# A change to a kernel

A Trainium2 kernel in raw Bass. Each change is traced through the code before it is run; then its result is given, and at the end why.

## The inputs

From the reference program:

~~~python
D_MODEL = 1024
BATCH = 1
SEQ = 128
DEPTH = 2
DEC_BATCH = 1
DEC_SEQ = 128
PAST_LEN = 128
GRID_W = 64
MIX_WIDTH = D_MODEL
DA_HEADS = 4
DA_QK = 64
DA_V = 2 * DA_QK
DA_WIDTH = DA_HEADS * DA_V
NA_HEADS = 4
NA_DIM = 64
NA_WIDTH = NA_HEADS * NA_DIM
NA_ROWS = 8
NA_COLS = 16
NA_QBLOCK = 16
NA_KBAND = 2 * NA_COLS
POOL_WINDOWS = (2, 4, 8, 16)
POOL_CH = 64
POOL_WIDTH = len(POOL_WINDOWS) * POOL_CH
IN_COLS = 3 * DA_WIDTH + 3 * NA_WIDTH + POOL_WIDTH
ROPE_THETA = 10000.0
Q_BLOCK = 128
N_EXPERTS = 64
TOP_K = 8
N_GROUPS = 8
TOPK_GROUPS = 4
EXPERT_DIM = 256
SHARED_DIM = 256
ROUTED_SCALE = 2.5
EPS = 1e-6
NEG = -1e30
kernel_name = 'hybrid_diffattn_natten_pool_moe_prefix_step'
_drawn_inputs = setup_inputs
def setup_inputs(seed: int = 0) -> dict:
    key = jax.random.key(seed)
    ks = iter(jax.random.split(key, 40))
    D = D_MODEL
    def nrm(shape, s):
        return jax.random.normal(next(ks), shape, jnp.float32) * s
    return {
        'x_prompt': nrm((BATCH, SEQ, D), 1.0),
        'x_sample': nrm((DEC_BATCH, DEC_SEQ, D), 1.0),
        'cache_diff_k': nrm((DEC_BATCH, DEPTH, PAST_LEN, DA_HEADS, 2 * DA_QK), 1.0),
        'cache_diff_v': nrm((DEC_BATCH, DEPTH, PAST_LEN, DA_HEADS, DA_V), 1.0),
        'cache_na_k': nrm((DEC_BATCH, DEPTH, PAST_LEN, NA_HEADS, NA_DIM), 1.0),
        'cache_na_v': nrm((DEC_BATCH, DEPTH, PAST_LEN, NA_HEADS, NA_DIM), 1.0),
        'c': nrm((DEC_BATCH, D), 1.0),
        'c_ctx': nrm((D,), 1.0),
        'w_ada': nrm((DEPTH, D, 6 * D), 0.5 * D ** -0.5),
        'b_ada': nrm((DEPTH, 6 * D), 0.02),
        'g_pre_mix': 1.0 + nrm((DEPTH, D), 0.02),
        'g_post_mix': 1.0 + nrm((DEPTH, D), 0.02),
        'g_pre_ffn': 1.0 + nrm((DEPTH, D), 0.02),
        'g_post_ffn': 1.0 + nrm((DEPTH, D), 0.02),
        'w_in': nrm((DEPTH, D, IN_COLS), D ** -0.5),
        'w_out': nrm((DEPTH, MIX_WIDTH, D), MIX_WIDTH ** -0.5),
        'diff_lambda': nrm((DEPTH, 4, DA_QK), 0.1),
        'g_diff': 1.0 + nrm((DEPTH, DA_V), 0.02),
        'na_bias': nrm((DEPTH, NA_HEADS, 2 * NA_ROWS - 1, 2 * NA_COLS - 1), 0.1),
        'pool_w': nrm((DEPTH, len(POOL_WINDOWS), POOL_CH, POOL_CH), POOL_CH ** -0.5),
        'pool_scale': 1.0 + nrm((DEPTH, POOL_WIDTH), 0.02),
        'w_router': nrm((DEPTH, D, N_EXPERTS), D ** -0.5),
        'b_router': nrm((DEPTH, N_EXPERTS), 0.01),
        'w_gate': nrm((DEPTH, N_EXPERTS, D, EXPERT_DIM), D ** -0.5),
        'w_up': nrm((DEPTH, N_EXPERTS, D, EXPERT_DIM), D ** -0.5),
        'w_down': nrm((DEPTH, N_EXPERTS, EXPERT_DIM, D), EXPERT_DIM ** -0.5),
        'ws_gate': nrm((DEPTH, D, SHARED_DIM), D ** -0.5),
        'ws_up': nrm((DEPTH, D, SHARED_DIM), D ** -0.5),
        'ws_down': nrm((DEPTH, SHARED_DIM, D), SHARED_DIM ** -0.5),
    }
def setup_inputs(seed=0):
    import zlib
    import numpy as np
    out = dict(_drawn_inputs(seed))
    spreads = {}
    factors = {'g_post_ffn': 3.71, 'na_bias': 5.89, 'pool_scale': 3.372}
    for name, (base, spread) in spreads.items():
        noise = np.random.default_rng([zlib.crc32(name.encode()), seed]).standard_normal(out[name].shape)
        drawn = base * np.exp(spread * noise) if base else spread * noise
        out[name] = __import__('jax').numpy.asarray(drawn.astype(out[name].dtype))
    for name, factor in factors.items():
        out[name] = (out[name] * factor).astype(out[name].dtype)
    return out
~~~

## The kernel

This version passes the check below. Parts that the changes do not touch are left out, as marked.

~~~python
import math
from contextlib import ExitStack
import numpy as np
import concourse.bass as bass
from concourse import mybir
D = 1024
DEPTH = 2
T = 128
NG = 2
PAST = 128
P = 128
KT = D // P
DA_H, DA_QK, DA_V = 4, 64, 128
DA_W = DA_H * DA_V
NA_H, NA_DIM = 4, 64
NA_W = NA_H * NA_DIM
NA_ROWS, NA_COLS, GRID_W = 8, 16, 64
WINDOWS = (2, 4, 8, 16)
POOL_CH = 64
IN_COLS = 3 * DA_W + 3 * NA_W + len(WINDOWS) * POOL_CH
NA_AT = 3 * DA_W
POOL_AT = NA_AT + 3 * NA_W
N_EXP, F = 64, 256
FT = F // P
N_EXP_GROUPS, TOP_GROUPS = 8, 4
ROUTED_SCALE = 2.5
EPS = 1e-6
NEG = -1e30
HALF = 512
SLOTS = 64
PAIRS = N_EXP // 2
ROUNDS = NG * T // SLOTS
VISITS = PAIRS * ROUNDS
NULL = VISITS
BIG = 3e38
ADA = 6
ITEM = 12288
GU, DN = 4096, 8192
BLOCK, RING = 4096, 6
QUARTER = D // 4
BCAST = NG * 4
EARLY = 2
ADA_IN_ATTENTION = (((2, 1), (2, 1)), ((1, 0), (1, 0)))
ADA_AFTER_OUT = (1, 1)
def ada_order(layer):
    out = [("ada", layer, i, a) for i in range(3 if layer else EARLY, ADA) for a in range(2)]
    if layer + 1 < DEPTH:
        out += [("ada", layer + 1, i, a) for i in range(3) for a in range(2)]
    return out
def blocks_before_experts(layer):
    first = [("ada", 0, i, a) for i in range(EARLY) for a in range(2)] if layer == 0 else []
    ada = ada_order(layer)
    n = len(ada) - 2 * ADA_AFTER_OUT[layer]
    assert n == 2 * sum(sum(g) for g in ADA_IN_ATTENTION[layer])
    def split(name, parts):
        return [b for k in range(parts) for b in ((name, k), ("hi", name, k))]
    return first + [("spare", 0), ("spare", 1)] + split("in", 5) + ada[:n] + split("out", 2) + ada[n:] + [("shared_gu",), ("shared_dn",)]
STATIC = [blocks_before_experts(l) for l in range(DEPTH)]
FIRST_BLOCK = [sum(len(b) for b in STATIC[:l]) for l in range(DEPTH)]
SPLIT = [(l, b[1:]) for l, blocks in enumerate(STATIC) for b in blocks if b[0] == "hi"]
VECTORS = [b for blocks in STATIC for b in blocks if b[0] == "ada"]
PAIR_AT = [(FIRST_BLOCK[l] + len(STATIC[l])) % RING for l in range(DEPTH)]
assert all(p % 3 == 0 for p in PAIR_AT)
def const_layout():
    at, where = 0, {}
    for name, n in (("ident", P), ("cos", 64), ("sin", 32), ("band", 4 * P), ("before", 64),
                    ("slot", SLOTS), ("row", 1), ("visit", VISITS), ("earlier", P), ("minus_half", 4)):
        where[name] = (at, n)
        at += n
    return where, at
def program(nc, io):
    f32, f32r, bf16, i32 = mybir.dt.float32, mybir.dt.float32r, mybir.dt.bfloat16, mybir.dt.int32
    ALU, ACT, AX = mybir.AluOpType, mybir.ActivationFunctionType, mybir.AxisListType
# ... lines 74 to 76 left out
    def sb(name, shape, dt=f32, at=None):
        size = int(np.prod(shape[1:])) * (2 if dt == bf16 else 4)
        size = (size + 31) // 32 * 32
        start = cursor[0] if at is None else at
        if at is None:
            cursor[0] += size
        assert start + size <= 229344, (name, start + size)
        return nc.alloc_sbuf_tensor_at(name, shape, dt, offset=start)
    W = sb("weights", [P, 2 * ITEM])
# ... lines 86 to 112 left out
    U = sb("U", [P, NG, IN_COLS])
# ... lines 114 to 131 left out
    def comb_of(g):
        K = T * (1 + g)
        return U[:, g, 0:DA_H * K].rearrange("p (h k) -> p h k", h=DA_H)
# ... lines 135 to 147 left out
    RK = sb("slot_of", [P, NG, 2 * (VISITS + 1)])
# ... lines 149 to 180 left out
    C = {k: const[:, a:a + n] for k, (a, n) in where.items()}
    ident = C["ident"]
    ctx = ExitStack()
    with ctx:
        PS = ctx.enter_context(nc.psum_tensor("PS", [P, 8, HALF], f32))
        def sem(name):
            return ctx.enter_context(nc.semaphore(name))
# ... lines 188 to 214 left out
        LOOP = ("picked", "ga_mm", "xg_a", "xg_d", "gu_mm", "silu_done", "hid_done", "ht_mm", "hidT_done",
                "put_mm", "slots_done", "down_mm", "yhi_done", "ylo_done", "sc_mm",
                "gu_in0", "gu_in1", "dn_in0", "dn_in1")
        L = [{n: sem(f"{n}_{l}") for n in LOOP} for l in range(DEPTH)]
        block = ctx.enter_context(nc.Block())
        def rows(w):
            return w.rearrange("(p j) n -> p (j n)", p=P)
        def pair_at(l, buf):
            return (PAIR_AT[l] + 3 * buf) % RING * BLOCK
        def use_block(engine, layer, what):
            k = next(FIRST_BLOCK[l] + b.index(what) for l, b in enumerate(STATIC) if what in b and layer in (None, l))
            at = ring_of(k)
            engine.wait_ge(block_in[at], 16 * loads_of(k))
            return W[:, at * BLOCK:(at + 1) * BLOCK]
        def ring_of(k):
            return k % RING
        def loads_of(k):
            every = [b for layer in STATIC for b in layer]
            return sum({"shared_gu": 2, "hi": 0, "spare": 0}.get(every[m][0], 1) for m in range(k % RING, k + 1, RING))
# ... lines 234 to 251 left out
        def split_block(l, name, part):
            m = SPLIT.index((l, (name, part)))
            k = FIRST_BLOCK[l] + STATIC[l].index((name, part))
            at, hi = ring_of(k) * BLOCK, ring_of(k + 1) * BLOCK
            return m, k, W[:, at:at + BLOCK], Wr[:, at:at + BLOCK], Wr[:, hi:hi + BLOCK]
        def load_pair(sp, l, buf, expert, names=("w_gate", "w_up", "w_down")):
            at = pair_at(l, buf)
            gu = W[:, at:at + 2 * GU].rearrange("p (e g n) -> p e g n", e=2, g=2)
            dn = W[:, at + DN:at + ITEM].rearrange("p (e n) -> p e n", e=2)
            for name in names:
                dst, done = {"w_gate": (gu[:, :, 0, :], "gu_in"), "w_up": (gu[:, :, 1, :], "gu_in"), "w_down": (dn, "dn_in")}[name]
                src = io[name][l, bass.ds(expert, 2), :, :].rearrange("e (p j) n -> p e (j n)", p=P)
                sp.dma_start(dst, src).then_inc(L[l][f"{done}{buf}"], 16)
        @block.sync
        def _(sp):
            sp.dma_start(c_in[:, 0, :], io["c_ctx"].rearrange("(p j) -> p j", p=P)).then_inc(c_loaded, 16)
            sp.dma_start(c_in[:, 1, :], io["c"][0, :].rearrange("(p j) -> p j", p=P)).then_inc(c_loaded, 16)
            for l in range(DEPTH):
                for m, what in enumerate(STATIC[l]):
                    k = FIRST_BLOCK[l] + m
                    at = ring_of(k)
# ... lines 273 to 280 left out
                    def cols(name, layer, a, n):
                        return io[name][layer].rearrange("(p j) n -> p j n", p=P)[:, :, a:a + n]
# ... lines 283 to 293 left out
                    each = dst.shape[1] // len(src)
                    for n, from_ in enumerate(src):
                        to = dst[:, n * each:(n + 1) * each].rearrange("p (j n) -> p j n", n=from_.shape[2])
                        sp.dma_start(to, from_).then_inc(block_in[at], 16)
# ... lines 298 to 309 left out
                with sp.Fori(2, count, 2) as i:
                    for b in range(2):
# ... lines 312 to 318 left out
                        load_pair(sp, l, b, expert, ("w_down",))
            for g, name in enumerate(("y_prompt", "y_sample")):
                sp.wait_ge(resid, NG * (2 * DEPTH - 1) + g + 1)
                sp.dma_start(io[name][0], x[:, g, :]).then_inc(y_out, 16)
# ... lines 323 to 327 left out
            def idle():
                if broadcasts[0]:
                    pool.wait_ge(bcast, broadcasts[0])
                if steps[0]:
                    pool.wait_ge(pool_step, steps[0])
            def step(ins):
                ins.then_inc(pool_step, 1)
                steps[0] += 1
            def broadcast(part, k):
                idle()
                for g in range(NG):
                    for q in range(4):
                        nc.gpsimd.partition_broadcast(mb[:, k, g, q * QUARTER:(q + 1) * QUARTER],
                                                      modv[32 * q:32 * q + 1, 3 * part + k, g, :]).then_inc(bcast, 1)
                        broadcasts[0] += 1
            def root(q):
                idle()
                for g in range(NG):
                    pool.wait_ge(squares, NG * q + g + 1)
                    step(nc.gpsimd.tensor_scalar(rstd[:, g:g + 1], ss[:, g:g + 1], EPS, None, ALU.add))
                    pool.wait_ge(pool_step, steps[0])
                    nc.gpsimd.tensor_tensor(rstd[:, g:g + 1], rstd[:, g:g + 1], C["minus_half"][:, 0:1], ALU.pow).then_inc(rstd_ready, 1)
                pool.wait_ge(rstd_ready, NG * (q + 1))
            def root_of_heads(n):
                idle()
                pool.wait_ge(oa_ms, n)
                nc.gpsimd.tensor_tensor(rstd[:, 4:8], rstd[:, 4:8], C["minus_half"], ALU.pow).then_inc(oa_rstd, 1)
                pool.wait_ge(oa_rstd, n)
# ... lines 356 to 363 left out
                def small(dst, src):
                    pool.dma_start(dst, src).then_inc(small_in, 16)
# ... lines 366 to 427 left out
        def _(pe):
            mm = nc.tensor.matmul
            def transpose_rows(g, banks):
                for j in range(KT):
                    src = h[:, g, :].rearrange("t (p j) -> t j p", j=KT)[:, j, :]
                    last = nc.tensor.transpose(PS[:, banks + j // 4, (j % 4) * P:(j % 4 + 1) * P], src, ident)
                last.then_inc(tr_mm, 1)
            def hT_wait(r, g):
                pe.wait_ge(hT_a, NG * r + g + 1)
                pe.wait_ge(hT_d, NG * r + g + 1)
            def attention(l, g):
                n = NG * l + g + 1
                K = T * (1 + g)
# ... lines 441 to 455 left out
                for hh in range(DA_H):
                    for m in range(2):
# ... lines 458 to 460 left out
                        else:
                            bank, col = 3 + 2 * m + hh // 2, (hh % 2) * K
                            mm(PS[:, bank, col:col + T], qkT[r0:r0 + 64, hh, :], qkT[r0:r0 + 64, 4 + hh, :], start=True, stop=True)
                            last = mm(PS[:, bank, col + T:col + K], qkT[r0:r0 + 64, hh, :], cacheT[r0:r0 + 64, hh, :], start=True, stop=True)
                last.then_inc(sd_mm, 1)
                for w in range(4):
# ... lines 467 to 470 left out
                def other_scores():
                    for hh in range(NA_H // 2):
                        for par in range(2):
                            r0 = 64 * par
                            col = hh * K
                            last = mm(PS[:, 5 + par, col:col + T], qkT[r0:r0 + 64, 8 + hh, :], qkT[r0:r0 + 64, 10 + hh, :], start=True, stop=True)
                            if g:
                                last = mm(PS[:, 5 + par, col + T:col + K], qkT[r0:r0 + 64, 8 + hh, :], cacheT[r0:r0 + 64, 4 + hh, :], start=True, stop=True)
                    last.then_inc(ns_mm, 1)
# ... lines 480 to 541 left out
            last_in = {}
            def modulate(halves, bank):
                if bank in last_in:
                    pe.wait_ge(mod_ready, last_in[bank])
                started[0] += 1
                last_in[bank] = started[0]
                for what in halves:
                    w = use_block(pe, None, what).rearrange("p (j n) -> p j n", n=D)
                    for j in range(4):
                        for q in range(4):
                            jj = 4 * what[3] + j
                            last = mm(PS[32 * q:32 * q + 32, bank, 0:QUARTER], cb[:, jj, :, :].rearrange("p g c -> p (g c)"),
                                      w[:, j, q * QUARTER:(q + 1) * QUARTER], start=jj == 0, stop=jj == KT - 1,
                                      tile_position=(0, 32 * q))
                    last.then_inc(ada_mm, 1)
            def modulation(l, n, banks):
                for k in range(n):
                    modulate([pending[l].pop(0) for _ in range(2)], banks[k])
# ... lines 560 to 562 left out
            for l in range(DEPTH):
                S = L[l]
# ... lines 565 to 578 left out
                pe.wait_ge(small_in, 160 * (l + 1))
                for k in range(6):
                    src = cdk[:, k * P:(k + 1) * P] if k < 4 else cnk[:, (k - 4) * P:(k - 3) * P]
                    last = nc.tensor.transpose(PS[:, 6 + k // 4, (k % 4) * P:(k % 4 + 1) * P], src, ident)
                last.then_inc(ct_mm, 1)
                pe.wait_ge(ct_ready, l + 1)
                attention(l, 0)
                attention(l, 1)
                for g in range(NG):
                    pe.wait_ge(cat_done, NG * l + g + 1)
                    transpose_rows(g, 2 * g)
                for n in range(2):
                    split_product(l, "out", n, 3 * l + 1, [5 + n, 3 + n], wo_mm)
                modulation(l, ADA_AFTER_OUT[l], (7,))
                assert not pending[l]
                for g in range(NG):
                    pe.wait_ge(h_ready, NG * (2 * l + 1) + g + 1)
                    transpose_rows(g, 2 * g)
                hT_wait(3 * l + 2, 1)
                pe.wait_ge(router_in, 32 * (l + 1))
                pe.wait_ge(mod_ready, started[0])
                for g in range(NG):
                    for j in range(KT):
                        last = mm(PS[:, 7, g * N_EXP:(g + 1) * N_EXP], hT[:, j, g, :], wr[:, j, :], start=j == 0, stop=j == KT - 1)
                last.then_inc(rlog_mm, 1)
                wsg = use_block(pe, l, ("shared_gu",)).rearrange("p (g j n) -> p g j n", g=2, j=KT)
                for g in range(NG):
                    for j in range(KT):
                        last = mm(PS[:, 4 + g, :].rearrange("p (a n) -> p a n", a=2), hT[:, j, g, :], wsg[:, :, j, :],
                                  start=j == 0, stop=j == KT - 1)
                    last.then_inc(sh_mm, 1)
                    if g == 0:
                        pe.wait_ge(mask_ready, l + 1)
                        mm(PS[:, 7, 128:192], earlier[:, :], maskb[:, 0, :], start=True, stop=True)
                        mm(PS[:, 7, 192:256], earlier[:, :], maskb[:, 1, :], start=True, stop=False)
                        mm(PS[:, 7, 192:256], ones[:, :], maskb[:, 0, :], start=False, stop=True)
                        mm(PS[:, 7, 256:320], ones[:, :], maskb[:, 0, :], start=True, stop=False)
                        mm(PS[:, 7, 256:320], ones[:, :], maskb[:, 1, :], start=False, stop=True).then_inc(rank_mm, 1)
                pe.wait_ge(sh_hid, NG * (l + 1))
                for g in range(NG):
                    for j in range(FT):
                        src = shid[:, g, :].rearrange("t (p j) -> t j p", j=FT)[:, j, :]
                        last = nc.tensor.transpose(PS[:, 6, (2 * g + j) * P:(2 * g + j + 1) * P], src, ident)
                last.then_inc(sht_mm, 1)
                pe.wait_ge(item_ready, l + 1)
                mm(PS[0:1, 7, 320:448], item[:, 0:1], ident, start=True, stop=True).then_inc(item_mm, 1)
                pe.wait_ge(shT_ready, l + 1)
                wsd = use_block(pe, l, ("shared_dn",))
                for g in range(NG):
                    for n in range(2):
                        for j in range(FT):
                            last = mm(PS[:, 2 * g + n, :], shT[:, g, j, :],
                                      wsd[:, j * D + n * HALF:j * D + (n + 1) * HALF],
                                      start=j == 0, stop=j == FT - 1, skip_group_check=True)
                last.then_inc(shd_mm, 1)
                def gather(u, half):
                    for j in range(4):
                        jj = 4 * half + j
                        for g in range(NG):
                            for part in range(3):
                                last = mm(PS[:, 5, j * P:(j + 1) * P], x3[:, g, part, jj, :], pick[:, u % 2, g, 0:P],
                                          start=(g, part) == (0, 0), stop=(g, part) == (1, 2), skip_group_check=True)
                    last.then_inc(S["ga_mm"], 1)
                def scatter_prep(u):
                    for g in range(NG):
                        nc.tensor.transpose(PS[:, 6, 64 * g:64 * (g + 1)].bitcast(bf16), pick[:, u % 2, g, 0:P], ident16[:, :])
                    for g in range(NG):
                        last = mm(PS[:, 6, 128:134], pick[:, u % 2, g, 0:P], pick[:, u % 2, g, P:P + 6],
                                  start=g == 0, stop=g == NG - 1, skip_group_check=True)
                    last.then_inc(S["put_mm"], 1)
                def scatter(u):
                    for g in range(NG):
                        for part, y in enumerate((yhi, ylo)):
                            for n in range(2):
                                last = mm(PS[:, 2 * g + n, :], put[:, u % 2, g * T:(g + 1) * T], y[:, n * HALF:(n + 1) * HALF],
                                          start=False, stop=False, skip_group_check=True)
                    last.then_inc(S["sc_mm"], 1)
                def gate_up(b, js):
                    w = W[:, pair_at(l, b):pair_at(l, b) + 2 * GU].rearrange("p (e g j n) -> p e g j n", e=2, g=2, j=KT)
                    for j in js:
                        for e in range(2):
                            last = mm(PS[64 * e:64 * e + 64, 4, :].rearrange("p (a n) -> p a n", a=2),
                                      xgT[:, b, j, 64 * e:64 * e + 64], w[:, e, :, j, :],
                                      start=j == 0, stop=j == KT - 1, skip_group_check=True)
                    return last
                def visit(i, b):
                    pe.wait_ge(S[f"gu_in{b}"], i * 16 + 32)
                    pe.wait_ge(S["xg_a"], i + (b + 1))
                    pe.wait_ge(S["xg_d"], i + (b + 1))
                    pe.wait_ge(S["ylo_done"], i * 2 + (2 * b + 2))
                    gate_up(b, range(4))
                    pe.wait_ge(S["xg_a"], i + (b + 2))
                    gather(b + 1, 1)
                    gate_up(b, range(4, KT)).then_inc(S["gu_mm"], 1)
                    pe.wait_ge(S["slots_done"], i + (b + 1))
                    scatter(b + 1)
                    scatter_prep(b + 1)
                    pe.wait_ge(S["hid_done"], i + (b + 1))
                    for j in range(FT):
                        src = hid[:, :].rearrange("t (p j) -> t j p", j=FT)[:, j, :]
                        last = nc.tensor.transpose(PS[:, 7, j * P:(j + 1) * P], src, ident)
                    last.then_inc(S["ht_mm"], 1)
                    pe.wait_ge(S["hidT_done"], i + (b + 1))
                    pe.wait_ge(S["slots_done"], i + (b + 2))
                    pe.wait_ge(S[f"dn_in{b}"], i * 8 + 16)
                    w = W[:, pair_at(l, b) + DN:pair_at(l, b) + ITEM].rearrange("p (e j n) -> p e j n", e=2, j=FT)
                    for n, bank in enumerate((6, 4)):
                        for j in range(FT):
                            for e in range(2):
                                last = mm(PS[64 * e:64 * e + 64, bank, :], hidT[:, j, 64 * e:64 * e + 64],
                                          w[:, e, j, n * HALF:(n + 1) * HALF], start=j == 0, stop=j == FT - 1,
                                          skip_group_check=True)
                        last.then_inc(S["down_mm"], 1)
                    pe.wait_ge(S["picked"], i + (b + 3))
                    pe.wait_ge(S["xg_d"], i + (b + 2))
                    gather(b, 0)
                pe.wait_ge(x3_ready, NG * (l + 1))
                pe.wait_ge(table_ready, l + 1)
                pe.wait_ge(shT_ready, l + 1)
                count = pe.value_load(n_visits[0:1, 0:1], min_val=PAIRS, max_val=VISITS)
                pe.wait_ge(S["picked"], 1)
                gather(0, 0)
                scatter_prep(0)
                pe.wait_ge(S["xg_a"], 1)
                gather(0, 1)
                pe.wait_ge(S["picked"], 2)
                pe.wait_ge(S["xg_d"], 1)
                gather(1, 0)
                with pe.Fori(0, count, 2) as i:
                    for b in range(2):
                        visit(i, b)
                pe.wait_ge(S["ylo_done"], count * 2 + 2)
                scatter(1)
                pe.wait_ge(S["sc_mm"], count + 1)
                mm(PS[0:1, 7, 0:1], ident[:, 0:1], ident[:, 0:1], start=True, stop=True).then_inc(acc_done, 1)
        @block.scalar
        def _(act):
            run = nc.scalar.activation
            def rows_out(r):
                for g in range(NG):
                    act.wait_ge(tr_mm, NG * r + g + 1)
                    run(hT[:, 0:4, g, :], PS[:, 2 * g, :].rearrange("p (j t) -> p j t", j=4), ACT.Copy).then_inc(hT_a, 1)
            def high_rows(r):
                for g in range(NG):
                    act.wait_ge(tr_mm, NG * r + g + 1)
                    for b in range(2):
                        last = run(hThi[:, 4 * b:4 * b + 4, g, :], PS[:, 2 * g + b, :].rearrange("p (j t) -> p j t", j=4), ACT.Copy)
                    last.then_inc(hT_a, 1)
            def high_weights(l, name, part):
                m, k, w, _, hi = split_block(l, name, part)
                if k + 1 - RING >= FIRST_BLOCK[l]:
                    block_done(act, k + 1 - RING)
                act.wait_ge(block_in[ring_of(k)], 16 * loads_of(k))
                run(hi, w, ACT.Copy).then_inc(w_high, 1)
            def norm_squares(src, ready=None, count=0):
                for g in range(NG):
                    if ready is not None:
                        act.wait_ge(ready, count + g + 1)
                    run(h[:, g, :], src(g), ACT.Square, scale=D ** -0.5, accum_out=ss[:, g:g + 1]).then_inc(squares, 1)
            def attention(l, g):
                n = NG * l + g + 1
                K, nb = T * (1 + g), 1 + g
                act.wait_ge(qk_mm, n)
                run(qkT[:, 0:4, :], PS[:, 0, :].rearrange("p (k t) -> p k t", k=4), ACT.Copy)
                run(qkT[:, 8:12, :], PS[:, 2, :].rearrange("p (k t) -> p k t", k=4), ACT.Copy).then_inc(qk_a, 1)
                act.wait_ge(pt_mm, n)
                run(pooledT, PS[:, 2, 0:256].rearrange("p (w t) -> p w t", w=2), ACT.Copy).then_inc(pt_ready, 1)
                act.wait_ge(sd_max, n)
                if g == 0:
                    act.wait_ge(rope_done, l + 1)
                for k in range(8):
                    src = PS[:, 3 + k // 4, (k % 4) * K:(k % 4 + 1) * K] if g == 0 else PS[:, 3 + k // 2, (k % 2) * K:(k % 2 + 1) * K]
                    last = run(probs[:, k, 0:K], src, ACT.Exp, bias=nm[:, k:k + 1], scale=DA_QK ** -0.5, accum_out=rs[:, k:k + 1])
                last.then_inc(sd_exp, 1)
                act.wait_ge(wt_mm, n)
                run(wT[:, 0:4, :], PS[:, 0, :].rearrange("p (k t) -> p k t", k=4), ACT.Copy).then_inc(wt_a, 1)
                act.wait_ge(ns_max, n)
                for k in range(NA_H):
                    src = PS[:, 5 + k // 2, (k % 2) * K:(k % 2 + 1) * K]
                    last = run(probs[:, k, 0:K], src, ACT.Exp, bias=nm[:, k:k + 1],
                               scale=NA_DIM ** -0.5 if g == 0 else 1.0, accum_out=rs[:, k:k + 1])
                last.then_inc(ns_exp, 1)
                act.wait_ge(pv_mm, n)
                run(sq, PS[:, 2, :], ACT.Square).then_inc(oa_sq, 1)
                act.wait_ge(nwt_mm, n)
                run(wT[:, 0:4, :], PS[:, 3, :].rearrange("p (k t) -> p k t", k=4), ACT.Copy).then_inc(nwt_a, 1)
            act.wait_ge(c_loaded, 32)
            run(silu_c[:, :, :], c_in[:, :, :], ACT.Silu).then_inc(c_silu, 1)
            for l in range(DEPTH):
                S = L[l]
                if l == 0:
                    act.wait_ge(x_in, 32)
                    norm_squares(lambda g: x[:, g, :])
                else:
                    norm_squares(lambda g: x[:, g, :], resid, NG * (2 * l - 1))
                high_weights(l, "in", 0)
                high_rows(3 * l)
                high_weights(l, "in", 1)
                act.wait_ge(lam_e_in, l + 1)
                run(nlam[:, 2:4], nlam[:, 2:4], ACT.Exp).then_inc(lam_e, 1)
                for n in range(5):
                    act.wait_ge(u_mm, 10 * l + 2 * n + 1)
                    run(U[:, 0, n * HALF:(n + 1) * HALF], PS[:, (4 + 2 * n) % 8, :], ACT.Copy).then_inc(u_a, 1)
                    if n < 3:
                        high_weights(l, "in", n + 2)
                act.wait_ge(ct_mm, l + 1)
                run(cacheT[:, 0:4, :], PS[:, 6, :].rearrange("p (k t) -> p k t", k=4), ACT.Copy)
                run(cacheT[:, 4:6, :], PS[:, 7, 0:256].rearrange("p (k t) -> p k t", k=2), ACT.Copy).then_inc(ct_ready, 1)
                attention(l, 0)
                attention(l, 1)
                high_weights(l, "out", 0)
                high_rows(3 * l + 1)
                high_weights(l, "out", 1)
                act.wait_ge(wo_mm, 2 * NG * (l + 1))
                norm_squares(lambda g: PS[:, 5 - 2 * g:7 - 2 * g, :].rearrange("p a n -> p (a n)"))
                norm_squares(lambda g: x[:, g, :], resid, 2 * NG * l)
                rows_out(3 * l + 2)
                act.wait_ge(rlog_mm, l + 1)
                run(s_[:, :, :], PS[:, 7, 0:NG * N_EXP].rearrange("p (g e) -> p g e", g=NG), ACT.Sigmoid).then_inc(s_ready, 1)
                act.wait_ge(kv_out, 64 * (l + 1))
                for g in range(NG):
                    run(x3[:, g, 0, :, :], h[:, g, :].rearrange("t (p j) -> t j p", j=KT), ACT.Copy).then_inc(x_hi, 1)
                for g in range(NG):
                    act.wait_ge(sh_mm, NG * l + g + 1)
                    run(ssilu[:, g, :], PS[:, 4 + g, 0:F], ACT.Sigmoid).then_inc(sh_silu, 1)
                for g in range(NG):
                    act.wait_ge(x_rest, NG * l + g + 1)
                    run(x3[:, g, 1, :, :], h[:, g, :].rearrange("t (p j) -> t j p", j=KT), ACT.Copy).then_inc(x_mid, 1)
                act.wait_ge(sht_mm, l + 1)
                run(shT[:, :, :, :], PS[:, 6, :].rearrange("p (g j t) -> p g j t", g=NG, j=FT), ACT.Copy).then_inc(shT_ready, 1)
                def gathered(b, half):
                    return xgT[:, b, 4 * half:4 * half + 4, :], PS[:, 5, :].rearrange("p (j s) -> p j s", j=4)
                act.wait_ge(table_ready, l + 1)
                run(silu[:, 0:P], ident, ACT.Silu).then_inc(act_step, 1)
                act.wait_ge(act_step, l + 1)
                count = act.value_load(n_visits[0:1, 0:1], min_val=PAIRS, max_val=VISITS)
                act.wait_ge(S["ga_mm"], 1)
                run(*gathered(0, 0), ACT.Copy).then_inc(S["xg_a"], 1)
                act.wait_ge(S["ga_mm"], 3)
                run(*gathered(1, 0), ACT.Copy).then_inc(S["xg_a"], 1)
                with act.Fori(0, count, 2) as i:
                    for b in range(2):
                        act.wait_ge(S["gu_mm"], i + (b + 1))
                        run(silu[:, :], PS[:, 4, 0:F], ACT.Silu).then_inc(S["silu_done"], 1)
                        act.wait_ge(S["ht_mm"], i + (b + 1))
                        run(hidT[:, :, :], PS[:, 7, 0:F].rearrange("p (j s) -> p j s", j=FT), ACT.Copy).then_inc(S["hidT_done"], 1)
                        for n, bank in enumerate((6, 4)):
                            act.wait_ge(S["down_mm"], i * 2 + (2 * b + n + 1))
                            run(yhi[:, n * HALF:(n + 1) * HALF], PS[:, bank, :], ACT.Copy).then_inc(S["yhi_done"], 1)
                        act.wait_ge(S["ga_mm"], i * 2 + (2 * b + 5))
                        run(*gathered(b, 0), ACT.Copy).then_inc(S["xg_a"], 1)
                act.wait_ge(acc_done, l + 1)
                norm_squares(lambda g: PS[:, 2 * g:2 * g + 2, :].rearrange("p a n -> p (a n)"))
        @block.vector
        def _(dve):
            v = nc.vector
            steps = [0]
            def step(ins):
                ins.then_inc(dve_step, 1)
                steps[0] += 1
            def settled():
                dve.wait_ge(dve_step, steps[0])
            def rows_out(r):
                for g in range(NG):
                    dve.wait_ge(tr_mm, NG * r + g + 1)
                    v.tensor_copy(hT[:, 4:8, g, :], PS[:, 2 * g + 1, :].rearrange("p (j t) -> p j t", j=4)).then_inc(hT_d, 1)
            def low_rows(r):
                for g in range(NG):
                    dve.wait_ge(hT_a, NG * r + g + 1)
                    for b in range(2):
                        js = slice(4 * b, 4 * b + 4)
                        last = v.tensor_tensor(hTlo[:, js, g, :], PS[:, 2 * g + b, :].rearrange("p (j t) -> p j t", j=4),
                                               hThi[:, js, g, :].bitcast(f32), ALU.subtract)
                    last.then_inc(hT_d, 1)
            def low_weights(l, name, part):
                m, _, w, lo, hi = split_block(l, name, part)
                dve.wait_ge(w_high, m + 1)
                v.tensor_tensor(lo, w, hi.bitcast(f32), ALU.subtract).then_inc(w_low, 1)
            vectors = [0]
            def finish_vector(bank):
                m = vectors[0]
                vectors[0] += 1
                _, layer, i, _ = VECTORS[2 * m]
                if layer:
                    dve.wait_ge(bcast, BCAST * (ADA * layer if i >= 3 else ADA * layer - 3))
                dve.wait_ge(vec_in, 16)
                if m:
                    dve.wait_ge(mod_ready, m)
                dve.wait_ge(ada_mm, 2 * m + 2)
                step(v.tensor_tensor(raw[:, :], PS[:, bank, 0:QUARTER], vec[:, 0, :], ALU.add))
                settled()
                if i % 3:
                    step(v.scalar_tensor_tensor(raw[:, :], raw[:, :], float(i % 3 == 1), vec[:, 1, :], ALU.add, ALU.mult))
                    settled()
                for g in range(NG):
                    last = v.stream_shuffle(modv[:, i, g, :], raw[:, :], [16 * g + ADA * layer + i] * 32)
                last.then_inc(mod_ready, 1)
            def pre_norm(q, bcasts):
                for g in range(NG):
                    dve.wait_ge(rstd_ready, NG * q + g + 1)
                    dve.wait_ge(bcast, bcasts)
                    step(v.scalar_tensor_tensor(h[:, g, :], x[:, g, :], rstd[:, g:g + 1], mb[:, 1, g, :], ALU.mult, ALU.mult))
                    settled()
                    v.tensor_tensor(h[:, g, :], h[:, g, :], mb[:, 0, g, :], ALU.add).then_inc(h_ready, 1)
            def post_norm(q, src, bcasts):
                for g in range(NG):
                    dve.wait_ge(rstd_ready, NG * q + g + 1)
                    dve.wait_ge(bcast, bcasts)
                    step(v.scalar_tensor_tensor(h[:, g, :], src(g), rstd[:, g:g + 1], mb[:, 2, g, :], ALU.mult, ALU.mult))
                    settled()
                    v.tensor_tensor(x[:, g, :], x[:, g, :], h[:, g, :], ALU.add).then_inc(resid, 1)
            def attention(l, g):
                n = NG * l + g + 1
                K, nb = T * (1 + g), 1 + g
                cat = h[:, g, :]
                dve.wait_ge(qk_mm, n)
                v.tensor_copy(qkT[:, 4:8, :], PS[:, 1, :].rearrange("p (k t) -> p k t", k=4)).then_inc(qk_d, 1)
# ... lines 896 to 961 left out
            v.memset(ones[:, :], 1.0).then_inc(consts16, 1)
            for bank in range(EARLY):
                finish_vector(bank)
            for l in range(DEPTH):
                S = L[l]
# ... lines 967 to 1054 left out
                def shared_hidden(g):
                    dve.wait_ge(sh_silu, NG * l + g + 1)
                    step(v.tensor_tensor(ssilu[:, g, :], PS[:, 4 + g, 0:F], ssilu[:, g, :], ALU.mult))
                    settled()
                    v.tensor_tensor(shid[:, g, :], PS[:, 4 + g, F:2 * F], ssilu[:, g, :], ALU.mult).then_inc(sh_hid, 1)
# ... lines 1060 to 1064 left out
                step(v.memset(RK[:, :, 2 * VISITS:], -1000.0))
                settled()
                for r in range(ROUNDS):
                    step(v.tensor_scalar(RK[:, :, r * N_EXP:(r + 1) * N_EXP], rk[:, :, :], -1000.0 - SLOTS * r, None, ALU.add))
                    step(v.tensor_scalar(act_[:, r * PAIRS:(r + 1) * PAIRS], nmx[:, :], SLOTS * r - 0.5, None, ALU.is_gt))
                settled()
                step(v.tensor_tensor_scan(incl[:, :], ones[:, :], act_[:, :], 0.0, ALU.mult, ALU.add))
                settled()
                step(v.tensor_tensor(pos[:, :], incl[:, :], act_[:, :], ALU.subtract))
                settled()
                step(v.scalar_tensor_tensor(pos[:, :], pos[:, :], C["row"], act_[:, :], ALU.is_equal, ALU.mult))
                step(v.tensor_scalar(item[:, 1:2], C["row"], incl[:, VISITS - 1:VISITS], float(NULL), ALU.is_ge, ALU.mult))
                settled()
                step(v.tensor_tensor(pos[:, :], pos[:, :], C["visit"], ALU.mult))
                settled()
                step(v.tensor_reduce(item[:, 2:3], pos[:, :], AX.X, ALU.add))
                settled()
                v.tensor_tensor(item[:, 0:1], item[:, 1:2], item[:, 2:3], ALU.add).then_inc(item_ready, 1)
                shared_hidden(1)
                for g in range(NG):
                    dve.wait_ge(x_mid, NG * l + g + 1)
                    blocks = h[:, g, :].rearrange("t (p j) -> t j p", j=KT)
                    v.tensor_tensor(x3[:, g, 2, :, :], blocks, x3[:, g, 1, :, :], ALU.subtract).then_inc(x3_ready, 1)
                step(v.tensor_scalar(n_visits[0:1, 0:1], incl[0:1, VISITS - 1:VISITS], 1.0, None, ALU.add))
                settled()
                step(v.tensor_scalar(n_visits[0:1, 0:1], n_visits[0:1, 0:1], 1, 1, ALU.logical_shift_right, ALU.logical_shift_left))
                step(v.memset(visits[0:1, VISITS:], NULL))
                step(v.memset(yhi[:, :].bitcast(f32), 0.0))
                step(v.memset(put[:, 1, :].bitcast(f32), 0.0))
                step(v.memset(slot_gate[:, :], 0.0))
                settled()
                for n in range(2):
                    v.memset(ylo[:, n * HALF:(n + 1) * HALF].bitcast(f32), 0.0).then_inc(S["ylo_done"], 1)
                dve.wait_ge(item_mm, l + 1)
                step(v.tensor_copy(visits[0:1, 0:VISITS], PS[0:1, 7, 320:448]))
                settled()
                v.sem_inc(table_ready, 1)
                def choose(u, visit):
                    slots = RK[:, :, bass.ds(visit * 2, 2)].unsqueeze(3).to_broadcast([P, NG, 2, SLOTS])
                    iota = C["slot"].unsqueeze(1).unsqueeze(1).to_broadcast([P, NG, 2, SLOTS])
                    v.tensor_tensor(pick[:, u % 2, :, 0:P].rearrange("p g (e s) -> p g e s", e=2), iota, slots, ALU.is_equal)
                    pair = visit & (PAIRS - 1)
                    v.tensor_copy(pick[:, u % 2, :, P:P + 6],
                                  G3[:, :, :, :].rearrange("p g e k -> p g (e k)")[:, :, bass.ds(pair * 6, 6)]).then_inc(S["picked"], 1)
                def slots_of(u):
                    v.tensor_copy(put[:, u % 2, :].rearrange("p (g t) -> p g t", g=NG),
                                  PS[:, 6, 0:128].rearrange("p (g t) -> p g t", g=NG).bitcast(bf16))
                    for e in range(2):
                        last = v.tensor_reduce(slot_gate[64 * e:64 * e + 64, u % 2:u % 2 + 1],
                                               PS[64 * e:64 * e + 64, 6, 128 + 3 * e:131 + 3 * e], AX.X, ALU.add)
                    last.then_inc(S["slots_done"], 1)
                count = dve.value_load(n_visits[0:1, 0:1], min_val=PAIRS, max_val=VISITS)
                choose(0, 0)
                choose(1, 1)
                dve.wait_ge(S["put_mm"], 1)
                slots_of(0)
                dve.wait_ge(S["ga_mm"], 2)
                v.tensor_copy(xgT[:, 0, 4:8, :], PS[:, 5, :].rearrange("p (j s) -> p j s", j=4)).then_inc(S["xg_d"], 1)
                with dve.Fori(0, count, 2) as i:
                    for b in range(2):
                        visit = dve.value_load(visits[0:1, bass.ds(i + (b + 2), 1)], min_val=0, max_val=NULL)
                        dve.wait_ge(S["ga_mm"], i * 2 + (2 * b + 4))
                        v.tensor_copy(xgT[:, 1 - b, 4:8, :], PS[:, 5, :].rearrange("p (j s) -> p j s", j=4)).then_inc(S["xg_d"], 1)
                        dve.wait_ge(S["silu_done"], i + (b + 1))
                        dve.wait_ge(S["slots_done"], i + (b + 1))
                        v.scalar_tensor_tensor(hid[:, :], PS[:, 4, F:2 * F], slot_gate[:, b:b + 1], silu[:, :], ALU.mult, ALU.mult)\
                            .then_inc(S["hid_done"], 1)
                        dve.wait_ge(S["put_mm"], i + (b + 2))
                        slots_of(b + 1)
                        choose(b, visit)
                        for n, bank in enumerate((6, 4)):
                            dve.wait_ge(S["yhi_done"], i * 2 + (2 * b + n + 1))
                            cols = slice(n * HALF, (n + 1) * HALF)
                            v.tensor_tensor(ylo[:, cols], PS[:, bank, :], yhi[:, cols].bitcast(f32), ALU.subtract).then_inc(S["ylo_done"], 1)
                post_norm(4 * l + 3, lambda g: PS[:, 2 * g:2 * g + 2, :].rearrange("p a n -> p (a n)"), BCAST * ADA * (l + 1))
OUTPUTS = (("y_prompt", (1, T, D)), ("y_sample", (1, T, D)), ("new_diff_k", (1, DEPTH, T, DA_H, 2 * DA_QK)),
           ("new_diff_v", (1, DEPTH, T, DA_H, DA_V)), ("new_na_k", (1, DEPTH, T, NA_H, NA_DIM)),
           ("new_na_v", (1, DEPTH, T, NA_H, NA_DIM)))
PASSED = ("x_prompt", "x_sample", "cache_diff_k", "cache_diff_v", "cache_na_k", "cache_na_v", "c", "c_ctx", "w_ada",
          "w_in", "w_out", "diff_lambda", "g_diff", "pool_w", "pool_scale", "w_router", "b_router",
          "w_gate", "w_up", "w_down", "ws_gate", "ws_up", "ws_down")
def constants():
    where, n = const_layout()
    out = np.zeros((P, n), np.float32)
    def put(name, a):
        at, m = where[name]
        out[:, at:at + m] = np.asarray(a, np.float32).reshape(P, m)
    t = np.arange(T)
    put("ident", np.eye(P))
    nf = DA_QK // 4
    pos = np.stack([t // GRID_W, t % GRID_W], -1).astype(np.float32)
    ang = pos[:, :, None] * np.power(np.float32(10000.0), -np.arange(nf, dtype=np.float32) / nf)
    put("cos", np.repeat(np.cos(ang)[:, :, None, :], 2, 2))
    put("sin", np.sin(ang))
    bands = []
    for w in WINDOWS:
        lo, hi = np.clip(t - w // 2, 0, T), np.clip(t + w // 2, 0, T)
        m = (t[:, None] >= lo) & (t[:, None] < hi)
        bands.append(m / (hi - lo) - np.eye(T))
    put("band", np.stack(bands, 1))
    put("before", np.broadcast_to(np.arange(8)[None, :] < np.arange(8)[:, None], (P, 8, 8)))
    put("slot", np.broadcast_to(np.arange(SLOTS), (P, SLOTS)))
    put("row", np.arange(P))
    put("visit", np.broadcast_to(np.arange(VISITS), (P, VISITS)))
    put("minus_half", np.full((P, 4), -0.5))
    put("earlier", t[:, None] < t[None, :])
    return out
def bias_grid(na_bias):
    t = np.arange(T)
    r, c = t // GRID_W, t % GRID_W
    start = np.clip(c - NA_COLS // 2, 0, GRID_W - NA_COLS)
    inside = (c[None, :] >= start[:, None]) & (c[None, :] < start[:, None] + NA_COLS)
    off_r = r[None, :] - r[:, None] + NA_ROWS - 1
    off_c = np.clip(c[None, :] - c[:, None] + NA_COLS - 1, 0, 2 * NA_COLS - 2)
    grid = na_bias[:, :, off_r, off_c]
    grid = np.where(inside, grid, np.float32(NEG))[:, [0, 2, 1, 3]]
    return np.ascontiguousarray(grid.transpose(0, 2, 1, 3))
def kernel(**inputs):
    import concourse.bacc as bacc
    from concourse.bass_utils import run_bass_kernel_spmd
    a = {k: np.asarray(x) for k, x in inputs.items()}
    arrays = {k: np.ascontiguousarray(a[k]) for k in PASSED}
    arrays["const"] = constants()
    arrays["na_bias_grid"] = bias_grid(a["na_bias"])
    bias = a["b_ada"].reshape(DEPTH, ADA, D)
    gain = bias.copy()
    for i, name in ((1, "g_pre_mix"), (2, "g_post_mix"), (4, "g_pre_ffn"), (5, "g_post_ffn")):
        gain[:, i] = a[name]
    vec_rows = np.zeros((4, NG, 16, 2, QUARTER), bias.dtype)
    for k, rows in enumerate((bias, gain)):
        vec_rows[:, :, 0:DEPTH * ADA, k] = rows.reshape(DEPTH * ADA, 4, QUARTER).transpose(1, 0, 2)[:, None]
    arrays["vec_rows"] = vec_rows.reshape(P, 2, QUARTER)
    nc = bacc.Bacc("TRN2", target_bir_lowering=False, num_devices=1)
    io = {k: nc.dram_tensor(f"in_{k}", v.shape, mybir.dt.from_np(v.dtype), kind="ExternalInput").ap() for k, v in arrays.items()}
    for name, shape in OUTPUTS:
        io[name] = nc.dram_tensor(f"out_{name}", shape, mybir.dt.float32, kind="ExternalOutput").ap()
    program(nc, io)
    r = run_bass_kernel_spmd(nc, [{f"in_{k}": v for k, v in arrays.items()}], core_ids=[0])
    return tuple(r.results[0][f"out_{name}"] for name, _ in OUTPUTS)
~~~

## The check

Each version is built for the chip and then run in the instruction-level simulator with its race detector on. The run must end, and the outputs must be finite and agree with the reference within bounds. A version can fail by a data race, a semaphore race, a deadlock, NaN or inf, wrong values, a read of memory that it has not written, or a refusal by the build. The simulator fills memory that was never written with NaN and refuses most reads of bytes that still belong to an earlier tile.

## Change 1, to the kernel above

~~~diff
--- before.py
+++ after.py
@@ -646,13 +646,14 @@
                         last = mm(PS[:, 6, 128:134], pick[:, u % 2, g, 0:P], pick[:, u % 2, g, P:P + 6],
                                   start=g == 0, stop=g == NG - 1, skip_group_check=True)
                     last.then_inc(S["put_mm"], 1)
-                def scatter(u):
-                    for g in range(NG):
+                def scatter(u, groups):
+                    for g in groups:
                         for part, y in enumerate((yhi, ylo)):
                             for n in range(2):
                                 last = mm(PS[:, 2 * g + n, :], put[:, u % 2, g * T:(g + 1) * T], y[:, n * HALF:(n + 1) * HALF],
                                           start=False, stop=False, skip_group_check=True)
-                    last.then_inc(S["sc_mm"], 1)
+                    if NG - 1 in groups:
+                        last.then_inc(S["sc_mm"], 1)
                 def gate_up(b, js):
                     w = W[:, pair_at(l, b):pair_at(l, b) + 2 * GU].rearrange("p (e g j n) -> p e g j n", e=2, g=2, j=KT)
                     for j in js:
@@ -665,24 +666,27 @@
                     pe.wait_ge(S[f"gu_in{b}"], i * 16 + 32)
                     pe.wait_ge(S["xg_a"], i + (b + 1))
                     pe.wait_ge(S["xg_d"], i + (b + 1))
-                    pe.wait_ge(S["ylo_done"], i * 2 + (2 * b + 2))
+                    pe.wait_ge(S["ylo_done"], i * 2 + (2 * b + 1))
                     gate_up(b, range(4))
                     pe.wait_ge(S["xg_a"], i + (b + 2))
                     gather(b + 1, 1)
                     gate_up(b, range(4, KT)).then_inc(S["gu_mm"], 1)
                     pe.wait_ge(S["slots_done"], i + (b + 1))
-                    scatter(b + 1)
-                    scatter_prep(b + 1)
+                    pe.wait_ge(S["ylo_done"], i * 2 + (2 * b + 2))
+                    scatter(b + 1, (0,))
                     pe.wait_ge(S["hid_done"], i + (b + 1))
                     for j in range(FT):
                         src = hid[:, :].rearrange("t (p j) -> t j p", j=FT)[:, j, :]
                         last = nc.tensor.transpose(PS[:, 7, j * P:(j + 1) * P], src, ident)
                     last.then_inc(S["ht_mm"], 1)
+                    scatter(b + 1, (1,))
+                    scatter_prep(b + 1)
                     pe.wait_ge(S["hidT_done"], i + (b + 1))
-                    pe.wait_ge(S["slots_done"], i + (b + 2))
                     pe.wait_ge(S[f"dn_in{b}"], i * 8 + 16)
                     w = W[:, pair_at(l, b) + DN:pair_at(l, b) + ITEM].rearrange("p (e j n) -> p e j n", e=2, j=FT)
-                    for n, bank in enumerate((6, 4)):
+                    for n, bank in enumerate((4, 6)):
+                        if n:
+                            pe.wait_ge(S["slots_done"], i + (b + 2))
                         for j in range(FT):
                             for e in range(2):
                                 last = mm(PS[64 * e:64 * e + 64, bank, :], hidT[:, j, 64 * e:64 * e + 64],
@@ -708,7 +712,7 @@
                     for b in range(2):
                         visit(i, b)
                 pe.wait_ge(S["ylo_done"], count * 2 + 2)
-                scatter(1)
+                scatter(1, (0, 1))
                 pe.wait_ge(S["sc_mm"], count + 1)
                 mm(PS[0:1, 7, 0:1], ident[:, 0:1], ident[:, 0:1], start=True, stop=True).then_inc(acc_done, 1)
         @block.scalar
@@ -822,7 +826,7 @@
                         run(silu[:, :], PS[:, 4, 0:F], ACT.Silu).then_inc(S["silu_done"], 1)
                         act.wait_ge(S["ht_mm"], i + (b + 1))
                         run(hidT[:, :, :], PS[:, 7, 0:F].rearrange("p (j s) -> p j s", j=FT), ACT.Copy).then_inc(S["hidT_done"], 1)
-                        for n, bank in enumerate((6, 4)):
+                        for n, bank in enumerate((4, 6)):
                             act.wait_ge(S["down_mm"], i * 2 + (2 * b + n + 1))
                             run(yhi[:, n * HALF:(n + 1) * HALF], PS[:, bank, :], ACT.Copy).then_inc(S["yhi_done"], 1)
                         act.wait_ge(S["ga_mm"], i * 2 + (2 * b + 5))
@@ -1132,7 +1136,7 @@
                         dve.wait_ge(S["put_mm"], i + (b + 2))
                         slots_of(b + 1)
                         choose(b, visit)
-                        for n, bank in enumerate((6, 4)):
+                        for n, bank in enumerate((4, 6)):
                             dve.wait_ge(S["yhi_done"], i * 2 + (2 * b + n + 1))
                             cols = slice(n * HALF, (n + 1) * HALF)
                             v.tensor_tensor(ylo[:, cols], PS[:, bank, :], yhi[:, cols].bitcast(f32), ALU.subtract).then_inc(S["ylo_done"], 1)
~~~

### Trace

1. The hunks in order. All semaphores named are per layer; let v = i + b be the visit.
   - `scatter(u, groups)`: selects which g are scattered into banks 2g, 2g+1, and `sc_mm` is incremented only if g=1 is included.
   - `visit`, first wait: `ylo_done` falls from 2v+2 to 2v+1 before `gate_up` (bank 4).
   - `visit`, middle: a new wait for `ylo_done` 2v+2, `scatter` of g=0, transposes to bank 7 with `ht_mm`, `scatter` of g=1, then `scatter_prep` (bank 6, `put_mm`).
   - `visit`, down product: banks go from (6, 4) to (4, 6); the `slots_done` v+2 wait moves to before n=1.
   - After the loop: `scatter(1, (0, 1))`.
   - ACT `yhi` and DVE `ylo`: bank order (4, 6).

2. `sc_mm` count. Each visit calls `scatter(b + 1, (0,))`, for which `NG - 1 in groups` is 1 in (0,), false, and `scatter(b + 1, (1,))`, which increments. The final call with (0, 1) increments once. With count visits the total is count+1, which is what `pe.wait_ge(S["sc_mm"], count + 1)` asks. `last` in each call is the last matmul of that call, and matmuls complete in program order by the Trainium skill's TensorE page, so the final increment still covers the g=0 part.

3. Is the weaker wait enough for bank 4? `ylo_done` starts with two memset increments. Visit v−1 adds n=0 as number 2v+1 and n=1 as 2v+2. With the new order n=0 is bank 4. Visit 0 waits 1, visit 1 waits 3, the last visit waits 2·count−1. Reaching 2v+1 means DVE has finished `v.tensor_tensor(ylo[:, cols], PS[:, bank, :], ...)` on bank 4, which itself followed `yhi_done` 2(v−1)+1, so ACT's read of bank 4 is over. `silu` and `hid` of visit v−1 read bank 4 earlier in that chain. In visit 0 the previous bank 4 users are the shared halves: ACT's sigmoid and `shared_hidden(0)`, both before `pe.wait_ge(sh_hid, NG * (l + 1))`. Bank 4 is free on every trip.

4. What else did the old wait protect between it and the new one? `gate_up(b, ...)` reads `xgT[:, b]`, guarded by `xg_a` and `xg_d` v+1. `gather(b + 1, 1)` writes bank 5, guarded by `xg_a` v+2; it reads `pick[:, (b+1)%2]`, chosen in visit v−1 and waited for as `picked` v+2 before that visit's last gather (visit 0: `picked` 2 before the loop). `gu_mm` then lets ACT overwrite `silu`; its reader, `hid` of v−1, was awaited by `hid_done` v. DVE may still be reading bank 6 for n=1 and ACT may still be copying bank 6; PE touches banks 4 and 5 only. ACT's `gathered` copy of bank 5 is covered by `xg_a` v+2. No hole.

5. `scatter` g=0 reads all of `yhi` and `ylo`, and the g=0 part of `put[:, (b+1)%2]`. The new wait 2v+2 sits just before it, so both halves are complete. In visit 0, `put[:, 1]` and `yhi` are zeroed under `settled()` before the two counted `ylo` memsets. The data is the finished result of visit v−1.

6. Does splitting the scatter expose `put`, `yhi` or `ylo` to overwriting before g=1 reads them? DVE's `slots_of(b + 1)` writes `put[:, (b+1)%2]` after `put_mm` v+2. That increment comes from `scatter_prep(b + 1)`, now after both scatters in PE order, so program-order completion covers the reads. ACT's `yhi` write waits for `down_mm` 2v+1, issued after both scatters; DVE's `ylo` write waits for `yhi_done`. A write between the parts is impossible.

7. `scatter_prep(b + 1)` writes bank 6, whose users before it are `slots_of` for visit v and the n=1 reads of visit v−1. `slots_done` v+1 covers the former: visit 0 needs 1 from `slots_of(0)`, and visit 1 needs 2. `ylo_done` 2v+2 covers DVE's bank 6 read and, through `yhi_done`, ACT's. Both waits precede it in the new text. Its reading of `pick[:, (b+1)%2]` also stands: visit v's `choose(b, visit)` writes the other buffer, and the next write to this one follows `put_mm` v+3.

8. Down n=0 into bank 4 without the `slots_done` wait. Bank 4's readers in visit v are ACT `silu` (0:F) and DVE `hid` (F:2F); `hid` waits `silu_done`, and PE waits `hid_done` v+1 before the transposes. Bank 4 is quiet, while DVE's concurrent `slots_of` is in bank 6. `hidT` is ready by `hidT_done`. For n=1, `if n: pe.wait_ge(S["slots_done"], i + (b + 2))` precedes the first write, so the `put` transposes and gate sums have been read from bank 6.

9. Collisions between readers: ACT's bank 6 copy needs `down_mm` 2v+2, after `slots_of`. DVE's bank 4 subtraction may run beside it, in a different bank. DVE's bank 6 subtraction needs `yhi_done` 2v+2. ACT then takes bank 5 after `ga_mm` 2v+5. ACT and PE during the moved scatter: bank 7 read against banks 2 and 3 written, then bank 6. All differ.

10. Could the moved `put_mm` make a cycle? Within a visit: PE `gu_mm` → ACT `silu_done` → DVE `hid_done` → PE `ht_mm`, `put_mm` → DVE `slots_done`, `picked`; ACT `hidT_done`. DVE reaches `put_mm` only after `hid`, and `hid` needs no `put_mm` of this visit beyond `slots_done` v+1, given earlier. PE's n=0 then gives ACT its first half; PE's n=1 needs `slots_done` v+2, which DVE issues before waiting for `yhi_done`. Visit 0: `put_mm` 1 before the loop, 2 within. The chain is acyclic.

11. Values and written bits. The column halves stay tied to n: `w[:, e, j, n * HALF:...]`, `yhi` and `ylo` all use n, and all three engines use (4, 6). Accumulators in banks 0–3 use `start=False` and are never started again in the loop; starts in 4, 6 and 7 clear only their own bank by the Trainium skill's PSUM page. In bank 6 the n=1 product starts anew after the prep has been consumed.

12. Semaphore order: `ylo_done` is incremented only by DVE, in strict FIFO order, so 2v+1 can be met only by the n=0 half. `down_mm` and `yhi_done` keep single producers. The SP waits before reloading weights are left out; the counts per visit and the order of `gu_mm` and `down_mm` are unchanged.

13. After the loop `ylo_done` count·2+2 covers both banks before `acc_done`; `put[:, 1]` belongs to visit count−1, since count is even. The riskiest new access is `gate_up` writing bank 4 under the looser wait, closed by the n=0 half now being bank 4 in `for n, bank in enumerate((4, 6))` on DVE. No fault is found; the forecast is a pass.

Verdict before the run: it passes the check (chance of passing: 93 in 100).

### Result

The version passed the check. It also gave the right result on a Trainium2 chip.

## Why change 1 passed

A near version failed with a data race:

~~~text
RaceCondition: Single-core race (core 0)
WRITE(put_92) without proper synchronization with prior op READ(put_92) which is PE instruction #982, but this WRITE is only synchronized with PE instructions through #976.
Prior Instruction I-1863 :  PE Matmult out=[dt.float32@PS_set+1536:[[4096, 128], [1, 512]]] in=[dt.float32r@y_lo_94_set+512:[[1024, 128], [1, 512]], dt.float32r@put_92_set+384:[[512, 128], [1, 128]]] start_tensor_calc=False stop_tensor_calc=False tile_size=(128, 128) tile_position=(0, 0)  update:S[sc_mm_0]++1
[cut]
~~~

From that version to this one (the hunks that bear on the fault; 3 others are left out):

~~~diff
--- before.py
+++ after.py
@@ -673,6 +673,6 @@
                     gate_up(b, range(4, KT)).then_inc(S["gu_mm"], 1)
                     pe.wait_ge(S["slots_done"], i + (b + 1))
+                    pe.wait_ge(S["ylo_done"], i * 2 + (2 * b + 2))
                     scatter(b + 1, (0,))
-                    scatter_prep(b + 1)
                     pe.wait_ge(S["hid_done"], i + (b + 1))
                     for j in range(FT):
@@ -681,9 +681,11 @@
                     last.then_inc(S["ht_mm"], 1)
                     scatter(b + 1, (1,))
+                    scatter_prep(b + 1)
                     pe.wait_ge(S["hidT_done"], i + (b + 1))
-                    pe.wait_ge(S["slots_done"], i + (b + 2))
                     pe.wait_ge(S[f"dn_in{b}"], i * 8 + 16)
                     w = W[:, pair_at(l, b) + DN:pair_at(l, b) + ITEM].rearrange("p (e j n) -> p e j n", e=2, j=FT)
-                    for n, bank in enumerate((6, 4)):
+                    for n, bank in enumerate((4, 6)):
+                        if n:
+                            pe.wait_ge(S["slots_done"], i + (b + 2))
                         for j in range(FT):
                             for e in range(2):
~~~

The place easiest to break is `put`. `scatter(b + 1, (0,))` and `scatter(b + 1, (1,))` both read `put[:, u % 2, ...]`, while DVE's `slots_of(b + 1)` overwrites that same buffer after `dve.wait_ge(S["put_mm"], i + (b + 2))`. The only increment that lets it go is in `scatter_prep(b + 1)`. Here that call stands after `scatter(b + 1, (1,))`, so the increment follows both scatters. The rule comes from the code together with the Trainium skill's TensorE page: matmuls start and complete in program order, so a later matmul's increment covers earlier ones, never later ones.

The near version called `scatter_prep(b + 1)` between the two scatters. Its message fits exactly: the prior read is a matmul into `PS_set+1536`, which is bank 3 (1536/512), reading `put_92_set+384`, the g=1 half of buffer 1, with `sc_mm_0` as its update. That is the last matmul of `scatter(b + 1, (1,))`. The write of `put_92`, likely `slots_of`, was ordered only through #976, before #982.

The bank swap to (4, 6) keeps the rest sound: `ylo_done` at 2v+1 (v = i + b) now means bank 4 is free for `gate_up`, and `slots_done` still precedes the bank 6 product.

The trace in hindsight. The forecast was right. Step 6 decided it: it tied DVE's write of `put` to `put_mm`, issued after both scatters, which is the order the near version lacked. Recounted: `put_mm` is v+2 once visit v's prep is done, `ga_mm` reaches 2v+5 at the visit's end, `ylo_done` is 2v+1 once the preceding n=0 half is done, and `sc_mm` ends at count+1. Step 13 named bank 4 under the looser wait as the riskiest access; the near run shows `put` broke in a sibling, and step 6 had already closed it. Step 12 leaves SP's reload waits on left-out lines; the passing run settles them for the simulator, and the stated correct chip result stands beside it.

To carry over. When a product is split and its parts moved past another instruction on the same engine, check that the increment which frees its source buffer for overwriting still comes after the last part that reads it.
